# A change to a kernel

A Trainium2 kernel in raw Bass. Each change is traced through the code before it is run; then its result is given, and at the end why.

## The inputs

From the reference program:

~~~python
D_MODEL = 1024
BATCH = 1
SEQ = 256
DEPTH = 2
EPS = 1e-6
HEAD_DIM = 64
ROPE_THETA = 10000.0
BLOCK = 128
SWA_HEADS = 8
SWA_KV_HEADS = 2
SWA_WINDOW = BLOCK
DSA_HEADS = 8
DSA_KV_HEADS = 2
IDX_HEADS = 4
IDX_DIM = 64
DSA_TOPK = 256
RET_HEADS = 4
RET_KEY_DIM = 64
RET_VAL_DIM = 128
RET_CHUNK = 128
POOL_WINDOWS = (2, 4, 8, 16)
POOL_GROUP_DIM = 128
N_BRANCH = 4
BRANCH_WIDTH = 512
MEM_LEN = 256
X_HEADS = 4
X_HEAD_DIM = D_MODEL // X_HEADS
D_FF = (7 * D_MODEL) // 2
N_EXPERTS = 8
TOP_K = 2
IN_SIZES = (
    SWA_HEADS * HEAD_DIM, SWA_KV_HEADS * HEAD_DIM, SWA_KV_HEADS * HEAD_DIM,
    DSA_HEADS * HEAD_DIM, DSA_KV_HEADS * HEAD_DIM, DSA_KV_HEADS * HEAD_DIM,
    IDX_HEADS * IDX_DIM, IDX_DIM, IDX_HEADS,
    RET_HEADS * RET_KEY_DIM, RET_HEADS * RET_KEY_DIM, RET_HEADS * RET_VAL_DIM, RET_HEADS * RET_VAL_DIM,
    len(POOL_WINDOWS) * POOL_GROUP_DIM,
    N_BRANCH * D_MODEL,
)
D_IN = sum(IN_SIZES)
kernel_name = "hybrid_gated_parallel_mixer_block"
def setup_inputs(seed: int = 0) -> dict:
    key = jax.random.key(seed)
    ks = jax.random.split(key, 24)
    f32 = jnp.float32
    n_dense = (DEPTH + 1) // 2
    n_moe = DEPTH // 2
    n_pool = len(POOL_WINDOWS)
    xw = X_HEADS * X_HEAD_DIM
    def dense(k, shape, fan_in):
        return jax.random.normal(k, shape, f32) * (fan_in ** -0.5)
    def gain(k, shape, scale=0.02):
        return 1.0 + scale * jax.random.normal(k, shape, f32)
    return {
        "x": jax.random.normal(ks[0], (BATCH, SEQ, D_MODEL), f32),
        "mem": jax.random.normal(ks[1], (BATCH, MEM_LEN, D_MODEL), f32),
        "positions": jnp.arange(SEQ, dtype=jnp.int32)[None, :]
        + jax.random.randint(ks[2], (BATCH, 1), 0, 1024, dtype=jnp.int32),
        "norm_mix": gain(ks[3], (DEPTH, D_MODEL)),
        "w_in": dense(ks[4], (DEPTH, D_MODEL, D_IN), D_MODEL),
        "attn_sink": 0.5 * jax.random.normal(ks[5], (DEPTH, SWA_HEADS), f32),
        "w_branch": dense(ks[6], (DEPTH, N_BRANCH, BRANCH_WIDTH, D_MODEL), BRANCH_WIDTH),
        "w_out": dense(ks[7], (DEPTH, D_MODEL, D_MODEL), D_MODEL),
        "pool_w": dense(ks[8], (DEPTH, n_pool, POOL_GROUP_DIM, POOL_GROUP_DIM), POOL_GROUP_DIM),
        "pool_scale": gain(ks[9], (DEPTH, n_pool * POOL_GROUP_DIM), 0.1),
        "norm_cross": gain(ks[10], (DEPTH, D_MODEL)),
        "norm_mem": gain(ks[11], (DEPTH, D_MODEL)),
        "w_xq": dense(ks[12], (DEPTH, D_MODEL, xw), D_MODEL),
        "w_xkv": dense(ks[13], (DEPTH, D_MODEL, 2 * xw), D_MODEL),
        "w_xo": dense(ks[14], (DEPTH, xw, D_MODEL), xw),
        "norm_ffn": gain(ks[15], (DEPTH, D_MODEL)),
        "dense_w_gu": dense(ks[16], (n_dense, D_MODEL, 2 * D_FF), D_MODEL),
        "dense_w_down": dense(ks[17], (n_dense, D_FF, D_MODEL), D_FF),
        "router_w": dense(ks[18], (n_moe, D_MODEL, N_EXPERTS), D_MODEL),
        "moe_w_gu": dense(ks[19], (n_moe, N_EXPERTS, D_MODEL, 2 * D_FF), D_MODEL),
        "moe_w_down": dense(ks[20], (n_moe, N_EXPERTS, D_FF, D_MODEL), D_FF),
        "norm_final": gain(ks[21], (D_MODEL,)),
    }
def setup_inputs(seed=0):
    import zlib
    import numpy as np
    out = dict(_drawn_inputs(seed))
    spreads = {}
    factors = {'attn_sink': 4.372, 'norm_cross': 2.667, 'norm_final': 2.747}
    for name, (base, spread) in spreads.items():
        noise = np.random.default_rng([zlib.crc32(name.encode()), seed]).standard_normal(out[name].shape)
        drawn = base * np.exp(spread * noise) if base else spread * noise
        out[name] = __import__('jax').numpy.asarray(drawn.astype(out[name].dtype))
    for name, factor in factors.items():
        out[name] = (out[name] * factor).astype(out[name].dtype)
    return out
~~~

## The kernel

This version passes the check below. Parts that the changes do not touch are left out, as marked.

~~~python
import math
from contextlib import ExitStack
import numpy as np
import concourse.bass as bass
from concourse import mybir
F32 = mybir.dt.float32
F32R = mybir.dt.float32r
I32 = mybir.dt.int32
U32 = mybir.dt.uint32
ALU = mybir.AluOpType
ACT = mybir.ActivationFunctionType
AX = mybir.AxisListType
P = 128
EPS = 1e-6
ROPE_THETA = 10000.0
HEAD_DIM = 64
# ... lines 17 to 30 left out
SLOTS = 6
CYCLE = 6
LEAD = 5
# ... lines 34 to 36 left out
UNIT = 512
XUNITS = 4
XW = [1024, 1024, 1024, 512]
# ... lines 40 to 44 left out
def plan_chunks():
# ... lines 46 to 48 left out
        for half in range(2):
# ... lines 50 to 55 left out
    order = []
    for c in chunks:
        if c.name in ("pu", "xo0"):
            pair = by_name["idx" if c.name == "pu" else "xo1"]
            order += [(c, 0), (pair, 0), (c, 1), (pair, 1)]
        elif c.name not in ("idx", "xo1"):
            order += [(c, i) for i in range(c.blocks)]
    for n, (c, i) in enumerate(order):
# ... lines 64 to 73 stand in the diff
    def at(self, turn, step):
        return turn * len(self.steps) + (self.steps.index(step) + 1)
GROUPS = ["a0", "a1", "b0", "b1"]
def plan_job():
    order = [(w, 0, i) for w in "gu" for i in range(pieces(0))]
# ... lines 79 to 100 left out
def build(nc, x_in, mem_in, positions, norm_mix, w_in, attn_sink, w_branch, w_out, pool_w, pool_scale,
          norm_cross, norm_mem, w_xq, w_xkv, w_xo, norm_ffn, dense_w_gu, dense_w_down, router_w,
          moe_w_gu, moe_w_down, norm_final, out):
    DEPTH, D = norm_mix.shape
    T = x_in.shape[1]
# ... lines 106 to 119 stand in the diff
    assert len(DENSE) == FFN_BLOCKS and sum(XW) == F and 2 * max(XW) <= 4 * UNIT
    assert len(JOB) % CYCLE == 0 and len(JOB) % EXPERT_LO == 0
    assert MIX_BLOCKS % CYCLE == 0 and FFN_BLOCKS % CYCLE == 0 and CYCLE == SLOTS
    SMALL = [small_uses(layer) for layer in range(DEPTH)]
    small_bank = [{name: i % 4 for i, name in enumerate(uses)} for uses in SMALL]
    ctx = ExitStack()
    with ctx:
# ... lines 127 to 132 left out
        def sem(name):
            return ctx.enter_context(nc.semaphore(name))
# ... lines 135 to 137 left out
        stat0 = sb("stat0", [P, 2, 8, T], F32R)
        stat1 = sb("stat1", [P, 2, 8, T], F32R)
        raw, low_in_place = sb_shared("raw", [P, SLOTS, 4, UNIT], "low_in_place", [P, SLOTS, 4, UNIT])
        w_hi = sb("w_hi", [P, SLOTS, 4, UNIT], F32R)
# ... lines 142 to 148 left out
        area_a, area_b = area[:, 0:2048], area[:, 2048:4096]
        expert_lo4 = area_low[:, 1024:3072]
        gate, gate_low = sb_shared("gate", [P, NT, 512], "gate_low", [P, NT * 512])
# ... lines 152 to 154 left out
        ident = sb("ident", [P, P])
# ... lines 156 to 175 left out
        rs_ffn = sb("rs_ffn", [P, NT])
# ... lines 177 to 190 left out
        def view(area, lo, *shape):
            n = int(np.prod(shape))
            names = "abcd"[:len(shape)]
            pat = f"p ({' '.join(names)}) -> p {' '.join(names)}"
            return area[:, lo:lo + n].rearrange(pat, **dict(zip(names, shape)))
# ... lines 196 to 208 left out
        kT_hi, qT_hi = view(expert_lo3, 0, 8, T), view(expert_lo3, 8 * T, 8, T)
        kT_lo, qT_lo = view(tok_low, 0, 8, T), view(expert_lo1, 0, 8, T)
        v_hi = view(expert_lo2, 0, NT, D)
        v_lo = [view(gate_low, 0, NT, 512), view(expert_lo3, 8 * T, NT, 512)]
# ... lines 213 to 220 stand in the diff
        choice_pick = view(flat_heads, 3072, 2 * NT, P)
        last_pick_t = view(expert_lo3, 3584, NT, P)
        y_first_hi = expert_lo3[:, 2048:2560]
# ... lines 224 to 257 left out
        bank = [ctx.enter_context(nc.psum_tensor(f"bank{i}", [P, 512], F32)) for i in range(8)]
        def acc(c, t):
            return bank[2 * c.parity + t]
# ... lines 261 to 274 left out
        raw_landed = [sem(f"raw_landed{i}") for i in range(SLOTS)]
# ... lines 276 to 278 left out
        lo_done = sem("lo_done")
        block_used = sem("block_used")
# ... lines 281 to 292 left out
        norm_dve = Signal(sem("norm_dve"), [f"{n} {s}" for n in norm_names for s in ("sq", "inv")])
# ... lines 294 to 319 left out
        soft_dve = {g: Signal(sem(f"soft_dve_{g}"), ["max", "sunk", "shift", "sink shift", "total", "inv"]
# ... lines 321 to 323 left out
        soft_act = {g: Signal(sem(f"soft_act_{g}"), ["exp"] + (["sink exp"] if g[0] == "a" else [])) for g in GROUPS}
        ret_act = Signal(sem("ret_act"), ["squares", "root"])
# ... lines 326 to 337 stand in the diff
        ffn_hi = Signal(sem("ffn_hi"), ["hi"])
        ffn_lo = Signal(sem("ffn_lo"), ["lo"])
# ... lines 340 to 347 left out
        gate_ready = Signal(sem("gate_ready"), ["gate"])
# ... lines 349 to 356 left out
        gather_full = Signal(sem("gather_full"), ["low", "high"])
        gather_hi = Signal(sem("gather_hi"), ["low", "high"])
        gather_lo = Signal(sem("gather_lo"), ["low", "high"])
# ... lines 360 to 374 left out
        def number(b):
            return b[0] * CYCLE + b[1]
        def slot(b):
            return b[1] % SLOTS
        def landed_at(b):
            return (b[0] + (b[1] // SLOTS + 1)) * 16
        def expert_width(b):
            return 4 * UNIT
        def expert_raw(b):
            return raw[:, slot(b), :, :].rearrange("p a n -> p (a n)")[:, 0:expert_width(b)]
        def expert_hi(b):
# ... lines 386 to 401 stand in the diff
        def job_base(j):
            return j * JOB_6 + EXPERTS_BASE
        def chunk_source(name, i, layer):
            rows = slice(i * 512, (i + 1) * 512)
# ... lines 406 to 418 left out
            if name.startswith("up"):
                branch, half = "ABCD".index(name[2]), int(name[3])
                return w_branch[layer, branch, :, half * 512:(half + 1) * 512].rearrange("(k p) n -> p k n", p=P)
            if name in TURNED:
                lo = int(name[-1]) * 256
# ... lines 424 to 436 stand in the diff
                row = v * XW[0] + i * 2 * P
                return moe_w_down[0, bass.ds(e, 1), row:row + 2 * P, :].rearrange("a (k p) n -> p (a k) n", p=P)
            col = v * XW[0] + "gu".index(which) * F
            rows = D // pieces(v)
# ... lines 441 to 455 left out
        def used_at(b):
            return number(b) + (1 + SLOTS)
        def chunk_at(layer, name):
            return used_at(chunk_block(layer, CH[name], CH[name].blocks - 1))
        def gain_at(layer, kind, k):
# ... lines 461 to 467 stand in the diff
            return i == pieces(v) - 1
        def sel_of(t):
# ... lines 470 to 478 left out
        def f32_of(ap):
            return ap.bitcast(F32)
        @block.sync
        def _(sp):
            def start(dst, src, landed=inputs_landed):
                sp.dma_start(dst, src).then_inc(landed, 16)
            def load_block(b, src, width=UNIT):
                sp.wait_ge(block_used, number(b) + 1)
                sp.dma_start(raw[:, slot(b), :, 0:width], src).then_inc(raw_landed[slot(b)], 16)
            def load_expert(e, o, base, after_use=False):
                b = (base, o)
                if after_use:
                    sp.wait_ge(block_used, number(b) + 1)
                else:
                    sp.wait_ge(lo_done, number(b) + 1)
                sp.dma_start(expert_raw(b).rearrange("p (k n) -> p k n", n=XW[JOB[o][1]] if JOB[o][0] != "d" else D),
                             expert_source(e, o)).then_inc(raw_landed[slot(b)], 16)
# ... lines 496 to 506 stand in the diff
                    sp.wait_ge(block_used, number((0, n)) + 1)
                    sp.dma_start(raw[0:64, n % SLOTS, :, :], rows[0]).then_inc(raw_landed[n % SLOTS], 16)
                    sp.dma_start(raw[64:128, n % SLOTS, :, :], rows[1]).then_inc(up_landed[half], 16)
                elif c.name == "kv":
                    load_block((0, n), chunk_source("kv", i, layer), 256)
                    sp.dma_start(raw[:, n % SLOTS, :, 256:512], chunk_source("kv second", i, layer)).then_inc(kv_landed[i], 16)
                elif c.name in TURNED:
                    sp.wait_ge(block_used, number((0, n)) + 1)
                    sp.dma_start(turned_view(raw, (0, n)), chunk_source(c.name, i, layer)).then_inc(raw_landed[n % SLOTS], 16)
# ... lines 516 to 672 left out
                gp.wait_ge(gather_full.sem, gather_full.at(j - 1, "high"))
# ... lines 674 to 690 left out
        def _(act):
# ... lines 692 to 699 left out
            def hi_planned(n):
                if n >= len(PLANNED):
                    expert_hi_of((EXPERTS_BASE, n - len(PLANNED)))
                    return
                layer, c, i = PLANNED[n]
                if layer == "dense":
                    hi((0, n))
                    return
                if c.name == "kv":
                    act.wait_ge(kv_landed[i], (layer + 1) * 16)
                if c.name[:3] in ("upA", "upB"):
                    act.wait_ge(up_landed[int(c.name[3])], (2 * layer + "AB".index(c.name[2]) + 1) * 16)
                hi((0, n), c.n)
# ... lines 713 to 850 left out
            def work(layer, name, i):
# ... lines 852 to 969 left out
                elif at == ("xo1", 1):
# ... lines 971 to 973 left out
                    else:
# ... lines 975 to 979 left out
                        act.activation(part_logits[:, :], bank[0][:, 0:T], ACT.Copy).then_inc(groups_copied, 1)
                        root_of_mean(norm_act, norm_dve, layer, "ffn sq")
            def router_rows(name, q):
                act.wait_ge(small_full.sem, full_at(1, name))
                for i, k in enumerate((2 * q, 2 * q + 1)):
# ... lines 985 to 1017 stand in the diff
                if which == "g" and last_piece(v, i):
                    act.wait_ge(block_used, used_at((job_base(j), o)))
                    if v or not first:
                        act.wait_ge(ffn_hid.sem, ffn_hid.at(turn - 1, "hid"))
# ... lines 1022 to 1026 left out
                elif first and (which, v, i) == ("d", 1, 1):
                    act.wait_ge(tables_full, 1)
                    act.activation(last_pick_t, bank[4][:, P:P + T].rearrange("p (t n) -> p t n", t=NT), ACT.Copy).then_inc(last_pick_turned, 1)
# ... lines 1030 to 1035 left out
                elif (which, v, i) == ("d", XUNITS - 1, 1):
# ... lines 1037 to 1039 left out
                    act.wait_ge(gate_ready.sem, gate_ready.at(j, "gate"))
                    if not first:
                        act.wait_ge(y_stored, j * 16)
                    act.activation(y_first_hi if last else y_sb[:, 0:512], bank[6][:, :], ACT.Copy,
                                   scale=gate_now[:, 0:1]).then_inc(y_first_copied.sem, 1)
# ... lines 1045 to 1047 left out
                act.wait_ge(ffn_tr.sem, ffn_tr.at(turn, "tr"))
# ... lines 1049 to 1101 left out
            for layer in range(DEPTH):
                for c, i in ORDER:
# ... lines 1104 to 1106 left out
                    if layer == 0:
                        first_layer_extras(c.name, i)
                    if c.name not in TURNED and (layer, c.name, i) != (DEPTH - 1, "xo1", 1):
# ... lines 1110 to 1117 stand in the diff
            hi_planned(len(PLANNED) - 1 + LEAD)
            for q in range(4):
                first_gathered(q)
# ... lines 1121 to 1131 left out
            act.activation(rt[:, 0:1], ss[:, 0:1], ACT.Sqrt, bias=eps_sb[:, 0:1], scale=1.0 / D).then_inc(ends_act.sem, 1)
# ... lines 1133 to 1136 left out
            act.activation(rt[:, 1:2], ss[:, 1:2], ACT.Sqrt, bias=rrs[:, 0, 0:1], scale=1.0 / D).then_inc(ends_act.sem, 1)
            act.wait_ge(ends_dve.sem, ends_dve.at(0, "inv1"))
            for half in range(2):
                cols = slice(half * 512, (half + 1) * 512)
# ... lines 1141 to 1144 left out
        def _(dve):
            def lo(b, width=UNIT):
# ... lines 1147 to 1149 left out
            def lo_planned(n):
                if n >= len(PLANNED):
                    return
                layer, c, i = PLANNED[n]
                lo((0, n), UNIT if layer == "dense" else c.n)
# ... lines 1155 to 1348 left out
                dve.wait_ge(sig.sem, sig.at(layer, "inv"))
# ... lines 1350 to 1370 left out
                dve.wait_ge(ret_dve.sem, ret_dve.at(layer, "inv"))
# ... lines 1372 to 1440 left out
            def turned_low(layer, name):
                n = int(name[-1])
                high, low = (kT_hi, kT_lo) if name[1] == "k" else (qT_hi, qT_lo)
                dve.wait_ge(turned_hi.sem, turned_hi.at(layer, name))
                dve.tensor_tensor(low[:, 2 * n:2 * n + 2, :], turned_sums[:, n % 2, :, :], f32_of(high[:, 2 * n:2 * n + 2, :]),
                                  ALU.subtract).then_inc(turned_lo.sem, 1)
# ... lines 1447 to 1457 left out
            def work_of(layer, name, i):
                at = (name, i)
                if at == ("pu", 0):
# ... lines 1461 to 1467 stand in the diff
                elif at == ("bq", 0):
                    if layer == 0:
# ... lines 1470 to 1606 left out
            def router_rows(name, q):
                dve.wait_ge(small_full.sem, full_at(1, name))
                for i, k in enumerate((2 * q, 2 * q + 1)):
# ... lines 1610 to 1650 stand in the diff
                if which == "u" and last_piece(v, i):
                    dve.wait_ge(ffn_silu.sem, ffn_silu.at(turn, "silu"))
                    dve.wait_ge(block_used, used_at((job_base(j), o)))
                    if v or not first:
                        dve.wait_ge(ffn_tr.sem, ffn_tr.at(turn - 1, "tr"))
# ... lines 1656 to 1661 left out
                elif (which, v, i) == ("d", 1 if first else 0, 3):
# ... lines 1663 to 1666 left out
                    dve.tensor_copy(gate_now[:, :], slot_gate[:, bass.ds(j, 1)]).then_inc(gate_ready.sem, 1)
# ... lines 1668 to 1677 left out
            def expert_turned(turn, v):
                dve.wait_ge(ffn_hi.sem, ffn_hi.at(turn, "hi"))
                for h in range(XW[v] // 512):
                    tiles = slice(4 * h, 4 * h + 4)
# ... lines 1682 to 1838 left out
            for kt in range(4):
# ... lines 1840 to 1843 left out
                ins.then_inc(lo_done if kt == 3 else first_lo, 1)
# ... lines 1845 to 1855 left out
            for layer in range(DEPTH):
                for c, i in ORDER:
# ... lines 1858 to 1860 left out
                    work_of(layer, c.name, i)
                    if c.name not in TURNED:
                        lo_planned(layer * LAYER_BLOCKS + c.numbers[i] + LEAD)
# ... lines 1864 to 1872 stand in the diff
                first_gathered(q)
            expert_job(0, True)
# ... lines 1875 to 1884 left out
            dve.tensor_scalar(rrs[:, 0, 0:1], rss[:, 0, 0:1], 1.0 / D, EPS, ALU.mult, ALU.add).then_inc(ends_dve.sem, 1)
# ... lines 1886 to 1891 left out
            for half in range(2):
                cols = slice(half * 512, (half + 1) * 512)
# ... lines 1894 to 1899 left out
        def _(pe):
            def product(dst, stationary, k, cols, b, low, kt, n, start, stop):
                x_hi, x_lo = stationary[:, 0, k, cols], stationary[:, 1, k, cols]
                wh, wl = w_hi[:, slot(b), kt, 0:n], low[:, kt, 0:n]
# ... lines 1904 to 1906 left out
            def consume(b, stationary, k0, dsts, n, first, last, low=in_place_lo, between=None, signal_rows=False):
                opening = number(b) == 0
                if not opening:
                    pe.wait_ge(lo_done, number(b) + (1 + SLOTS))
                for t, dst in enumerate(dsts):
                    if t and between is not None:
                        between()
                    for kt in range(4):
                        if opening and t == 0:
                            opening_piece(kt)
                        ins = product(dst[:, 0:n], stationary, k0 + kt, slice(t * P, (t + 1) * P), b, low(b), kt, n,
                                      first and kt == 0, last and kt == 3)
                    if t == 0 and signal_rows:
                        ins.then_inc(first_rows, 1)
                ins.then_inc(block_used, 1)
# ... lines 1922 to 1934 left out
            def emptied(layer, name):
                pe.wait_ge(bank_sem(layer, name), emptied_at(layer, name))
# ... lines 1937 to 2044 left out
            def cross_scores(layer, i):
                for t in range(NT):
                    b = opened(layer, f"xs{t}{i}")
                    for j in range(2):
                        for d in range(2):
                            k, rows, dst = 2 * (2 * i + j) + d, slice(t * P, (t + 1) * P), b[:, j * T:(j + 1) * T]
# ... lines 2051 to 2059 left out
            def cross_outs(layer, i):
# ... lines 2061 to 2063 left out
                for h in (2 * i, 2 * i + 1):
                    b = opened(layer, f"xt{h}")
                    for d in range(2):
                        for k in range(2):
                            dst = b[:, d * T:(d + 1) * T].rearrange("p (t n) -> p t n", t=NT)
                            high = v_hi[:, k, h * T + d * P:h * T + (d + 1) * P]
# ... lines 2070 to 2074 left out
                    ins.then_inc(small_full.sem, 1)
            def feed_rows(layer, half):
                released(layer, f"xo{half}")
# ... lines 2078 to 2084 stand in the diff
                at = (name, i)
                if at == ("pu", 0) and layer == 0:
                    pe.wait_ge(x_landed[2], 16)
# ... lines 2088 to 2093 left out
            def after(layer, name, i):
# ... lines 2095 to 2097 left out
                elif at == ("idx", 0) and layer == 0:
                    pe.wait_ge(more_landed, 4 * 16)
                    b = opened(0, "gains")
                    pe.transpose(b[:, 0:56], more_rows, ident[0:56, 0:56]).then_inc(small_full.sem, 1)
# ... lines 2102 to 2214 left out
            def stationary_of(name):
                if name.startswith("up"):
                    return stat1, (0 if name[2] in "DA" else 4)
# ... lines 2218 to 2223 stand in the diff
                for k0 in (0, 4):
                    if k0 and c.name == "xk0":
# ... lines 2226 to 2240 stand in the diff
                at = CHUNKS.index(c)
                if at >= 2 and i == 0:
                    released(layer, CHUNKS[at - 2].name)
                stationary, k0 = stationary_of(c.name)
                if c.name in TURNED:
                    turned_products(layer, c, chunk_block(layer, c, i), stationary)
                    after(layer, c.name, i)
                    return
                consume(chunk_block(layer, c, i), stationary, k0 + 4 * i, [acc(c, t) for t in range(NT)], c.n,
# ... lines 2250 to 2290 stand in the diff
                    x_hi, x_lo = stationary[:, 0, k0 + k, cols], stationary[:, 1, k0 + k, cols]
                    for h, dst in enumerate(dsts):
                        at = slice((k * len(dsts) + h) * 512, (k * len(dsts) + h) * 512 + 512)
# ... lines 2294 to 2297 left out
                ins.then_inc(block_used, 1)
            def last_products(b, dsts, stationary, k0, cols, ktiles):
                wh, wl = expert_hi(b), expert_low(b)
                for h, dst in enumerate(dsts):
                    for k in range(ktiles):
                        x_hi, x_lo = stationary[:, 0, k0 + k, cols], stationary[:, 1, k0 + k, cols]
# ... lines 2304 to 2307 left out
                    ins.then_inc(block_used if h else y_first_full.sem, 1)
# ... lines 2309 to 2313 left out
                        pe.wait_ge(ffn_silu.sem, ffn_silu.at(turn - 1, "silu"))
# ... lines 2315 to 2323 left out
                    pe.wait_ge(gather_lo.sem, gather_lo.at(j, "high"))
                elif (which, v, i) == ("g", 0, 2):
                    pe.wait_ge(gather_lo.sem, gather_lo.at(j, "high"))
                elif which == "u" and i == 0 and (v or not first):
                    pe.wait_ge(ffn_hid.sem, ffn_hid.at(turn - 1, "hid"))
                elif which == "d" and i == 0:
                    pe.wait_ge(ffn_lo.sem, ffn_lo.at(turn, "lo"))
# ... lines 2331 to 2339 left out
                    two, ktiles = 2 * "gu".index(which), KD // pieces(v)
# ... lines 2341 to 2357 left out
                    pe.wait_ge(ffn_lo.sem, ffn_lo.at(turn + 1, "lo"))
# ... lines 2359 to 2363 left out
                pe.wait_ge(ffn_hid.sem, ffn_hid.at(turn, "hid"))
# ... lines 2365 to 2454 left out
~~~

## The check

Each version is built for the chip and then run in the instruction-level simulator with its race detector on. The run must end, and the outputs must be finite and agree with the reference within bounds. A version can fail by a data race, a semaphore race, a deadlock, NaN or inf, wrong values, a read of memory that it has not written, or a refusal by the build. The simulator fills memory that was never written with NaN and refuses most reads of bytes that still belong to an earlier tile.

## Change 1, to the kernel above

~~~diff
--- before.py
+++ after.py
@@ -64,10 +64,10 @@
         c.numbers[i] = n
     return chunks, order
 def plan_dense(units):
-    order = [("g", 0, 0), ("u", 0, 0), ("g", 0, 1), ("u", 0, 1)]
+    order = [("g", 0), ("u", 0)]
     for u in range(1, units):
-        order += [(w, u, i) for w in "gu" for i in range(2)] + [("d", u - 1, i) for i in range(2)]
-    return order + [("d", units - 1, i) for i in range(2)]
+        order += [("g", u), ("u", u), ("d", u - 1)]
+    return order + [("d", units - 1)]
 class Signal:
     def __init__(self, sem, steps):
         self.sem, self.steps = sem, list(steps)
@@ -106,14 +106,14 @@
     NT = T // P
     KD = D // P
     E, F = moe_w_down.shape[1], moe_w_down.shape[2]
-    UNITS = F // UNIT
+    UNITS = F // 256
     JOBS_MAX = E + 3
-    assert NT == 2 and KD == 8 and UNITS == 7 and E == 8 and DEPTH == 2
+    assert NT == 2 and KD == 8 and UNITS == 14 and E == 8 and DEPTH == 2
     CHUNKS, ORDER = plan_chunks()
     CH = {c.name: c for c in CHUNKS}
     DENSE = plan_dense(UNITS)
     JOB = plan_job()
-    UNIT_BLOCKS = 6
+    UNIT_BLOCKS = 3
     MIX_BLOCKS = len(ORDER)
     FFN_BLOCKS = UNITS * UNIT_BLOCKS
     LAYER_BLOCKS = MIX_BLOCKS + FFN_BLOCKS
@@ -213,8 +213,10 @@
         x_probs_hi = view(area_low, 2048, NT, 8, P)
         x_probs_lo = [view(expert_lo3, 4 * i * T, NT, 4, P) for i in range(2)]
         merged = tok
-        hid = view(area_a, 0, NT, 512)
-        silu_g = view(area_b, 0, NT, 512)
+        sum_g, sum_u = view(area_a, 0, 2, T), view(area_a, 512, 2, T)
+        silu_g, hid = view(area_b, 0, 2, T), view(area_b, 512, 2, T)
+        flat_gate = gate[:, :, :].rearrange("p t n -> p (t n)")
+        spread, all_ones, scale_row = view(flat_gate, 0, NT, P), view(flat_gate, 256, P), view(flat_gate, 512, T)
         flat_heads = heads_t[:, :, :].rearrange("p a t -> p (a t)")
         y_sb = view(flat_heads, 2048, D)
         pick = view(flat_heads, 3072, NT, P)
@@ -326,12 +328,17 @@
         ret_dve = Signal(sem("ret_dve"), ["inv"])
         up_added = Signal(sem("up_added"), [f"{b}{h}" for b in "CAB" for h in range(2)])
         xsoft_dve = Signal(sem("xsoft_dve"), [f"{s}{i}" for i in range(2) for s in ("max", "shift0", "shift", "inv", "normed")])
-        dense_tr = Signal(sem("dense_tr"), ["tr"])
+        dense_sum = Signal(sem("dense_sum"), ["g", "u"])
+        dense_scaled = Signal(sem("dense_scaled"), ["g"])
         dense_silu = Signal(sem("dense_silu"), ["silu"])
         dense_hid = Signal(sem("dense_hid"), ["hid"])
         dense_hi = Signal(sem("dense_hi"), ["hi"])
         dense_lo = Signal(sem("dense_lo"), ["lo"])
         dense_acc = Signal(sem("dense_acc"), ["half0", "half1"])
+        dense_half = sem("dense_half")
+        scales_spread = sem("scales_spread")
+        scales_full = sem("scales_full")
+        scales_copied = sem("scales_copied")
         ffn_tr = Signal(sem("ffn_tr"), ["tr"])
         ffn_silu = Signal(sem("ffn_silu"), ["silu"])
         ffn_hid = Signal(sem("ffn_hid"), ["hid"])
@@ -386,16 +393,16 @@
             return w_hi[:, slot(b), :, :].rearrange("p a n -> p (a n)")[:, 0:expert_width(b)]
         def expert_low(b):
             return expert_lo_bufs[b[1] % EXPERT_LO][:, 0:expert_width(b)]
-        def turned_view(buffer, b):
-            return buffer[:, slot(b), :, :].rearrange("p a n -> p (a n)").rearrange("p (k n) -> p k n", n=256)
+        def turned_view(buffer, b, n=256):
+            return buffer[:, slot(b), :, :].rearrange("p a n -> p (a n)").rearrange("p (k n) -> p k n", n=n)
         def in_place_lo(b):
             return low_in_place[:, slot(b), :, :]
         def plus(b, k):
             return (b[0], b[1] + k)
         def chunk_block(layer, c, i):
             return (0, layer * LAYER_BLOCKS + c.numbers[i])
-        def dense_block(which, u, i):
-            return (0, MIX_BLOCKS + DENSE.index((which, u, i)))
+        def dense_block(which, u):
+            return (0, MIX_BLOCKS + DENSE.index((which, u)))
         PLANNED = ([(0, c, i) for c, i in ORDER] + [("dense", step, None) for step in DENSE]
                    + [(1, c, i) for c, i in ORDER])
         EXPERTS_BASE = LAYER_6 + MIX_6
@@ -424,13 +431,11 @@
                 return {"k": w_xkv, "q": w_xq}[name[1]][layer, :, lo:lo + 256].rearrange("(k p) n -> p k n", p=P)
             lo = int(name[-1]) * 512
             return w1({"out": w_out, "xkv": w_xkv, "xo": w_xo}[name[:-1]], lo, 512)
-        def gu_source(w, e, unit, which, i):
-            col = unit * UNIT + which * F
-            return w[bass.ds(e, 1), i * 512:(i + 1) * 512, bass.ds(col, UNIT)].rearrange(
-                "a (k p) n -> p (a k) n", p=P)
-        def down_source(w, e, unit, half):
-            return w[bass.ds(e, 1), bass.ds(unit * UNIT, UNIT), half * 512:(half + 1) * 512].rearrange(
-                "a (k p) n -> p (a k) n", p=P)
+        def dense_source(which, u):
+            if which == "d":
+                return dense_w_down[0, u * 256:(u + 1) * 256, :].rearrange("(k p) n -> p k n", p=P)
+            col = u * 256 + "gu".index(which) * F
+            return dense_w_gu[0, :, col:col + 256].rearrange("(k p) n -> p k n", p=P)
         def expert_source(e, o):
             which, v, i = JOB[o]
             if which == "d":
@@ -461,7 +466,7 @@
             col = ("mix", "cross", "mem", "ffn").index(kind) * 16 + layer * 8 + k
             return gains[:, col:col + 1]
         def hidden_t(part, u):
-            return stat1[:, part, 4 * (u % 2):4 * (u % 2) + 4, :]
+            return stat1[:, part, 2 * (u % 4):2 * (u % 4) + 2, :]
         def expert_hid_t(part, v):
             return stat1[:, part, 0:2 * pieces(v), (v % 2) * P:(v % 2) * P + P]
         def last_piece(v, i):
@@ -496,11 +501,10 @@
             def load_planned(n):
                 layer, c, i = PLANNED[n]
                 if layer == "dense":
-                    which, u, j = c
-                    if which == "d":
-                        load_block((0, n), down_source(dense_w_down, 0, u, j))
-                    else:
-                        load_block((0, n), gu_source(dense_w_gu, 0, u, "gu".index(which), j))
+                    which, u = c
+                    sp.wait_ge(block_used, number((0, n)) + 1)
+                    sp.dma_start(turned_view(raw, (0, n), D if which == "d" else 256), dense_source(which, u)
+                                 ).then_inc(raw_landed[n % SLOTS], 16)
                 elif c.name[:3] in ("upA", "upB"):
                     branch, half = "ABCD".index(c.name[2]), int(c.name[3])
                     rows = w_branch[layer, branch, :, half * 512:(half + 1) * 512].rearrange("(g m d) n -> g d m n", g=2, d=64)
@@ -985,33 +989,28 @@
                     ins = act.activation(feed_t[:, k, :], small(1, name)[:, i * T:(i + 1) * T], ACT.Copy,
                                          scale=gain_at(1, "ffn", k))
                 ins.then_inc(bank_sem(1, name), 1)
-            def dense_work(which, u, i):
-                if (which, u, i) == ("u", 0, 0):
+            def dense_work(which, u):
+                if (which, u) == ("g", 0):
                     split_gain(0, "f2", stat0, "ffn", 2)
                     split_gain(0, "f3", stat0, "ffn", 3)
                     norm_scale(0, "ffn", tok)
-                if which == "g" and i == 1:
+                elif which == "g":
+                    dense_silu_of(u)
+                elif which == "u":
                     if u == 0:
-                        act.wait_ge(norm_dve.sem, norm_dve.at(0, "ffn inv"))
-                    else:
-                        act.wait_ge(dense_hid.sem, dense_hid.at(u - 1, "hid"))
-                    act.wait_ge(block_used, used_at(dense_block("g", u, 1)))
-                    for t in range(NT):
-                        ins = act.activation(silu_g[:, t, :], bank[t][:, :], ACT.Silu, scale=rs_ffn[:, t:t + 1])
-                    ins.then_inc(dense_silu.sem, 1)
-                    if u:
-                        hidden_turned(u - 1, 4)
-                if (which, u, i) == ("d", UNITS - 2, 1):
-                    hidden_turned(UNITS - 1, 0)
-                if (which, u, i) == ("d", UNITS - 1, 1):
+                        dense_silu_of(0)
+                    act.wait_ge(dense_hid.sem, dense_hid.at(u, "hid"))
+                    if u >= 4:
+                        act.wait_ge(block_used, used_at(dense_block("d", u - 4)))
+                    act.activation(hidden_t(0, u), hid, ACT.Copy).then_inc(dense_hi.sem, 1)
+                elif u == UNITS - 1:
                     split_gain(1, "h0", stat0, "mix", 0)
                     split_gain(1, "h1", stat0, "mix", 1)
-            def hidden_turned(u, first):
-                act.wait_ge(dense_tr.sem, dense_tr.at(u, "tr"))
-                for t in range(NT):
-                    src = bank[first + t][:, :].rearrange("p (k n) -> p k n", k=4)
-                    ins = act.activation(hidden_t(0, u)[:, :, t * P:(t + 1) * P], src, ACT.Copy)
-                ins.then_inc(dense_hi.sem, 1)
+            def dense_silu_of(u):
+                act.wait_ge(dense_scaled.sem, dense_scaled.at(u, "g"))
+                if u:
+                    act.wait_ge(dense_hid.sem, dense_hid.at(u - 1, "hid"))
+                act.activation(silu_g, sum_g, ACT.Silu).then_inc(dense_silu.sem, 1)
             def expert_work(j, o, first, last):
                 which, v, i = JOB[o]
                 turn = j * XUNITS + v
@@ -1110,8 +1109,11 @@
                         hi_planned(layer * LAYER_BLOCKS + c.numbers[i] + LEAD)
                 if layer == 0:
                     for n, step in enumerate(DENSE):
+                        if step[1]:
+                            hi_planned(MIX_BLOCKS + n + LEAD)
                         dense_work(*step)
-                        hi_planned(MIX_BLOCKS + n + LEAD)
+                        if not step[1]:
+                            hi_planned(MIX_BLOCKS + n + LEAD)
             act.wait_ge(norm_dve.sem, norm_dve.at(1, "ffn inv"))
             act.activation(tok[:, 0, :], x[:, 0, :], ACT.Copy, scale=rs_ffn[:, 0:1])
             act.activation(tok[:, 1, :], x[:, 1, :], ACT.Copy, scale=rs_ffn[:, 1:2]).then_inc(tokens_act, 1)
@@ -1461,7 +1463,7 @@
                     if layer:
                         split_gain(layer, "h2", stat0, "mix", 2)
                         split_gain(layer, "h3", stat0, "mix", 3)
-                        dve.wait_ge(dense_acc.sem, dense_acc.at(UNITS - 1, "half1"))
+                        dve.wait_ge(dense_acc.sem, dense_acc.at(0, "half1"))
                         scale_of_rows(x, k_tok, rs_mix, norm_dve, norm_act, layer, "mix ")
                 elif at == ("idx", 1):
                     rotate(layer, "idx")
@@ -1610,41 +1612,74 @@
                     ins = dve.tensor_scalar(feed_t[:, k, :], small(1, name)[:, i * T:(i + 1) * T],
                                             gain_at(1, "ffn", k), None, ALU.mult)
                 ins.then_inc(bank_sem(1, name), 1)
-            def hidden_split(u, first):
+            def dense_sums(which, u):
+                dve.wait_ge(block_used, used_at(dense_block(which, u)))
+                if u and which == "g":
+                    dve.wait_ge(dense_silu.sem, dense_silu.at(u - 1, "silu"))
+                for j in range(2):
+                    ins = dve.tensor_reduce((sum_g if which == "g" else sum_u)[:, j, :],
+                                            bank[2 * "gu".index(which) + j][:, :].rearrange("p (a n) -> p n a", a=2), AX.X, ALU.add)
+                ins.then_inc(dense_sum.sem, 1)
+            def dense_scale(u):
+                dve.wait_ge(dense_sum.sem, dense_sum.at(u, "g"))
+                dve.tensor_tensor(sum_g, sum_g, scale_row.rearrange("p (a n) -> p a n", a=1).broadcast_to([P, 2, T]), ALU.mult
+                                  ).then_inc(dense_scaled.sem, 1)
+            def dense_hidden(u):
+                dve.wait_ge(dense_sum.sem, dense_sum.at(u, "u"))
+                dve.wait_ge(dense_silu.sem, dense_silu.at(u, "silu"))
+                dve.tensor_tensor(hid, silu_g, sum_u, ALU.mult).then_inc(dense_hid.sem, 1)
+            def dense_low(u):
                 dve.wait_ge(dense_hi.sem, dense_hi.at(u, "hi"))
-                for t in range(NT):
-                    cols = slice(t * P, (t + 1) * P)
-                    src = bank[first + t][:, :].rearrange("p (k n) -> p k n", k=4)
-                    ins = dve.tensor_tensor(hidden_t(1, u)[:, :, cols], src, f32_of(hidden_t(0, u)[:, :, cols]), ALU.subtract)
-                ins.then_inc(dense_lo.sem, 1)
-            def dense_work(which, u, i):
-                if (which, u, i) == ("u", 0, 0):
+                dve.tensor_tensor(hidden_t(1, u), hid, f32_of(hidden_t(0, u)), ALU.subtract).then_inc(dense_lo.sem, 1)
+            def dense_residual(half):
+                for t in range(NT):
+                    xs = x[:, t, half * 512:(half + 1) * 512]
+                    ins = dve.scalar_tensor_tensor(out=xs, in0=bank[4 + 2 * half + t][:, :], scalar=rs_ffn[:, t:t + 1], in1=xs,
+                                                   op0=ALU.mult, op1=ALU.add)
+                ins.then_inc(dense_acc.sem, 1)
+            def dense_work(which, u, n):
+                if (which, u) == ("g", 0):
                     split_gain(0, "f2", stat0, "ffn", 2)
                     split_gain(0, "f3", stat0, "ffn", 3)
                     dve.wait_ge(acc_free[CH["xo1"].parity].sem, acc_free[CH["xo1"].parity].at(0, "xo1"))
                     scale_of_rows(x, tok, rs_ffn, norm_dve, norm_act, 0, "ffn ")
-                if which == "g" and i == 1 and u:
-                    hidden_split(u - 1, 4)
-                if which == "u" and i == 1:
-                    dve.wait_ge(dense_silu.sem, dense_silu.at(u, "silu"))
-                    dve.wait_ge(block_used, used_at(dense_block("u", u, 1)))
-                    if u:
-                        dve.wait_ge(dense_tr.sem, dense_tr.at(u - 1, "tr"))
+                    dve.memset(all_ones, 1.0)
                     for t in range(NT):
-                        ins = dve.scalar_tensor_tensor(out=hid[:, t, :], in0=bank[2 + t][:, :], scalar=rs_ffn[:, t:t + 1],
-                                                       in1=silu_g[:, t, :], op0=ALU.mult, op1=ALU.mult)
-                    ins.then_inc(dense_hid.sem, 1)
-                if which == "d":
-                    if (u, i) == (UNITS - 2, 1):
-                        hidden_split(UNITS - 1, 0)
-                    if (u, i) == (UNITS - 1, 1):
+                        ins = dve.tensor_scalar(spread[:, t, :], ident[:, :], rs_ffn[:, t:t + 1], None, ALU.mult)
+                    ins.then_inc(scales_spread, 1)
+                    lo_planned(n)
+                    dense_sums("g", 0)
+                elif (which, u) == ("u", 0):
+                    dense_sums("u", 0)
+                    dve.wait_ge(scales_full, 1)
+                    dve.tensor_copy(scale_row, bank[4][:, 0:T]).then_inc(scales_copied, 1)
+                    dve.wait_ge(scales_copied, 1)
+                    dense_scale(0)
+                    dense_hidden(0)
+                    lo_planned(n)
+                elif which == "g":
+                    dense_sums("g", u)
+                    dense_scale(u)
+                    if u == 1:
+                        dense_low(0)
+                    lo_planned(n)
+                elif which == "u":
+                    dense_sums("u", u)
+                    dense_hidden(u)
+                    if u == UNITS - 1:
+                        dense_low(u)
+                    lo_planned(n)
+                else:
+                    if u + 1 < UNITS - 1:
+                        dense_low(u + 1)
+                    elif u == UNITS - 1:
+                        dve.wait_ge(dense_half, 1)
+                        dense_residual(0)
                         split_gain(1, "h0", stat0, "mix", 0)
                         split_gain(1, "h1", stat0, "mix", 1)
-                    dve.wait_ge(block_used, used_at(dense_block("d", u, i)))
-                    for t in range(NT):
-                        xs = x[:, t, i * 512:(i + 1) * 512]
-                        ins = dve.tensor_tensor(xs, xs, bank[4 + 2 * i + t][:, :], ALU.add)
-                    ins.then_inc(dense_acc.sem, 1)
+                        dve.wait_ge(block_used, used_at(dense_block("d", u)))
+                        dense_residual(1)
+                    lo_planned(n)
             def expert_work(j, o, first, last):
                 which, v, i = JOB[o]
                 turn = j * XUNITS + v
@@ -1864,9 +1899,8 @@
                     if (layer, c.name, i) != (DEPTH - 1, "xo1", 1):
                         first_expert_lows(layer * LAYER_BLOCKS + c.numbers[i])
                 if layer == 0:
-                    for n, step_ in enumerate(DENSE):
-                        dense_work(*step_)
-                        lo_planned(MIX_BLOCKS + n + LEAD)
+                    for n, (which, u) in enumerate(DENSE):
+                        dense_work(which, u, MIX_BLOCKS + n + LEAD)
             route()
             first_expert_lows(len(PLANNED) - 1)
             for q in range(4):
@@ -2078,7 +2112,7 @@
                 rows_t(layer, f"f{2 * half}", x, 2 * half)
                 rows_t(layer, f"f{2 * half + 1}", x, 2 * half + 1)
             def mix_rows(half):
-                pe.wait_ge(dense_acc.sem, dense_acc.at(UNITS - 1, f"half{half}"))
+                pe.wait_ge(dense_acc.sem, dense_acc.at(0, f"half{half}"))
                 rows_t(1, f"h{2 * half}", x, 2 * half)
                 rows_t(1, f"h{2 * half + 1}", x, 2 * half + 1)
             def within(layer, name, i):
@@ -2218,6 +2252,17 @@
                 if name[:2] in ("xk", "xo"):
                     return stat1, 0
                 return stat0, 0
+            def turned_half(dsts, wh, wl, moving, k0):
+                for j, dst in enumerate(dsts):
+                    cols = slice(j * P, (j + 1) * P)
+                    whole, high = dst[:, :].rearrange("p (a n) -> p a n", a=2), dst[:, 0:T]
+                    steps = [(part, k) for part in ((0, 1) if k0 == 0 else (1, 0)) for k in range(k0, k0 + 4)]
+                    for part, k in steps:
+                        if part:
+                            ins = pe.matmul(high, wl[:, k, cols], moving[:, 0, k, :], start=False, stop=False)
+                        else:
+                            ins = pe.matmul(whole, wh[:, k, cols], moving[:, 0:2, k, :], start=(k == 0), stop=(k == KD - 1))
+                return ins
             def turned_products(layer, c, b, moving):
                 pe.wait_ge(lo_done, number(b) + (1 + SLOTS))
                 wh, wl = turned_view(w_hi, b), turned_view(low_in_place, b)
@@ -2226,15 +2271,7 @@
                         pe.wait_ge(mem_split.sem, mem_split.at(layer, "6"))
                     elif k0 and c.name == "xq0":
                         emptied(layer, "c3")
-                    for j in range(2):
-                        cols = slice(j * P, (j + 1) * P)
-                        whole, high = acc(c, j)[:, :].rearrange("p (a n) -> p a n", a=2), acc(c, j)[:, 0:T]
-                        steps = [(part, k) for part in ((0, 1) if k0 == 0 else (1, 0)) for k in range(k0, k0 + 4)]
-                        for part, k in steps:
-                            if part:
-                                ins = pe.matmul(high, wl[:, k, cols], moving[:, 0, k, :], start=False, stop=False)
-                            else:
-                                ins = pe.matmul(whole, wh[:, k, cols], moving[:, 0:2, k, :], start=(k == 0), stop=(k == KD - 1))
+                    ins = turned_half([acc(c, j) for j in range(2)], wh, wl, moving, k0)
                 ins.then_inc(block_used, 1)
             def mix_block(layer, c, i):
                 ready(layer, c.name, i)
@@ -2250,41 +2287,71 @@
                         i == 0, i == c.blocks - 1, between=lambda: within(layer, c.name, i),
                         signal_rows=(layer, c.name, i) == (DEPTH - 1, "xo1", 1))
                 after(layer, c.name, i)
-            def turn_hidden(u, first):
-                pe.wait_ge(dense_hid.sem, dense_hid.at(u, "hid"))
-                for t in range(NT):
-                    for k in range(4):
-                        ins = pe.transpose(bank[first + t][:, k * P:(k + 1) * P], hid[:, t, k * P:(k + 1) * P], ident[:, :])
-                ins.then_inc(dense_tr.sem, 1)
-            def dense_within(which, u, i):
-                if (which, u, i) == ("d", UNITS - 2, 1):
-                    turn_hidden(UNITS - 1, 0)
-                elif (which, u, i) == ("d", UNITS - 1, 1):
-                    mix_rows(0)
-            def dense_unit_block(which, u, i):
-                b = dense_block(which, u, i)
-                if which == "d":
-                    if i == 0:
+            def dense_turned(which, u, k0):
+                b, two = dense_block(which, u), 2 * "gu".index(which)
+                wh, wl = turned_view(w_hi, b), turned_view(low_in_place, b)
+                return turned_half([bank[two], bank[two + 1]], wh, wl, stat0, k0)
+            def dense_down(u, h, tiles):
+                b = dense_block("d", u)
+                wh, wl = turned_view(w_hi, b, D), turned_view(low_in_place, b, D)
+                cols = slice(h * 512, (h + 1) * 512)
+                for t in tiles:
+                    rows, dst = slice(t * P, (t + 1) * P), bank[4 + 2 * h + t][:, :]
+                    for k in range(2):
+                        x_hi, x_lo = hidden_t(0, u)[:, k, rows], hidden_t(1, u)[:, k, rows]
+                        first, last = u == 0 and k == 0, u == UNITS - 1 and k == 1
+                        pe.matmul(dst, x_hi, wh[:, k, cols], start=first, stop=False)
+                        pe.matmul(dst, x_hi, wl[:, k, cols], start=False, stop=False)
+                        ins = pe.matmul(dst, x_lo, wh[:, k, cols], start=False, stop=last)
+                return ins
+            def dense_ready(which, u):
+                pe.wait_ge(lo_done, number(dense_block(which, u)) + (1 + SLOTS))
+            def dense_first_units():
+                emptied(0, "f1")
+                dense_ready("g", 0)
+                dense_turned("g", 0, 0)
+                feed_rows(0, 1)
+                dense_ready("u", 0)
+                dense_turned("u", 0, 0)
+                emptied(0, "f3")
+                dense_turned("g", 0, 4).then_inc(block_used, 1)
+                dense_turned("u", 0, 4).then_inc(block_used, 1)
+                pe.wait_ge(scales_spread, 1)
+                for t in range(NT):
+                    ins = pe.matmul(bank[4][:, t * P:(t + 1) * P], all_ones, spread[:, t, :], start=True, stop=True)
+                ins.then_inc(scales_full, 1)
+            def dense_last_units():
+                a, z, both = UNITS - 2, UNITS - 1, range(NT)
+                pe.wait_ge(dense_lo.sem, dense_lo.at(a, "lo"))
+                dense_ready("d", a)
+                dense_down(a, 0, both)
+                dense_down(a, 1, [0])
+                pe.wait_ge(dense_lo.sem, dense_lo.at(z, "lo"))
+                dense_ready("d", z)
+                dense_down(z, 0, both).then_inc(dense_half, 1)
+                dense_down(a, 1, [1]).then_inc(block_used, 1)
+                dense_down(z, 1, [0])
+                mix_rows(0)
+                dense_down(z, 1, [1]).then_inc(block_used, 1)
+            def dense_unit_block(which, u):
+                if u == 0 and which != "d":
+                    if which == "g":
+                        dense_first_units()
+                elif which == "d":
+                    if u == UNITS - 2:
+                        dense_last_units()
+                    elif u < UNITS - 2:
+                        if u == 0:
+                            pe.wait_ge(scales_copied, 1)
                         pe.wait_ge(dense_lo.sem, dense_lo.at(u, "lo"))
-                    if u:
-                        pe.wait_ge(dense_acc.sem, dense_acc.at(u - 1, f"half{i}"))
-                    consume(b, stat1, 4 * (u % 2), [bank[4 + 2 * i + t] for t in range(NT)], UNIT, True, True,
-                            between=lambda: dense_within(which, u, i))
-                    return
-                if u and i == 0:
-                    if which == "g":
-                        pe.wait_ge(dense_silu.sem, dense_silu.at(u - 1, "silu"))
-                    else:
-                        pe.wait_ge(dense_hid.sem, dense_hid.at(u - 1, "hid"))
-                if u == 0 and which == "g":
-                    emptied(0, "f3" if i else "f1")
-                consume(b, stat0, 4 * i, [bank[2 * "gu".index(which) + t] for t in range(NT)], UNIT, i == 0, i == 1)
-                if which == "g" and i == 1 and u:
-                    if u >= 2:
-                        pe.wait_ge(dense_acc.sem, dense_acc.at(u - 2, "half0"))
-                    turn_hidden(u - 1, 4)
-                if (which, u, i) == ("g", 0, 0):
-                    feed_rows(0, 1)
+                        dense_ready("d", u)
+                        dense_down(u, 0, range(NT))
+                        dense_down(u, 1, range(NT)).then_inc(block_used, 1)
+                else:
+                    pe.wait_ge(dense_sum.sem, dense_sum.at(u - 1, which))
+                    dense_ready(which, u)
+                    dense_turned(which, u, 0)
+                    dense_turned(which, u, 4).then_inc(block_used, 1)
             def expert_products(b, dsts, stationary, k0, cols, ktiles, first, last):
                 wh, wl = expert_hi(b), expert_low(b)
                 for k in range(ktiles):
~~~

### Trace

1. Hunks in order.
- `plan_dense` drops the half index: g/u/d per 256-wide unit.
- `UNITS` 7 → 14, `UNIT_BLOCKS` 6 → 3.
- New views: `sum_g`, `sum_u` (area_a), `silu_g`, `hid` (area_b), and `spread`, `all_ones`, `scale_row` in `gate`.
- `dense_tr` goes. `dense_sum`, `dense_scaled`, `dense_half`, `scales_spread`, `scales_full`, `scales_copied` arrive.
- `turned_view` gains `n`; `dense_block` and `dense_source` take two indices; `hidden_t` becomes four buffers of two k rows in stat1.
- Loader: one DMA per block into `turned_view`.
- ACT: silu from SBUF, `hidden_t(0,u)` from `hid`, `hi_planned` moved ahead of work for u > 0.
- DVE: sums, scale, hidden, low, residual. Waits on `dense_acc` use turn 0.
- PE: `turned_half` factored out, `dense_down` accumulates in banks 4..7 over all units, special first and last units.

2. Counts. F = 3584, so 3584/256 = 14. DENSE has 2 + 13·3 + 1 = 42 entries, and FFN_BLOCKS = 14·3 = 42, as 7·6 was. 42 % 6 = 0. Slots and `EXPERTS_BASE` stay.

3. Shapes. A g source of 1024 rows by 256 gives [128, 8, 256]; `turned_view(...,256)` on 2048 elements gives the same. A d source of 256 rows by 1024 gives [128, 2, 1024], matching n = D. Gate columns: spread 0..255, all_ones 256..383, scale_row 512..767, all within 1024. sum_g takes 0..511 of area_a and sum_u 512..1023; silu_g and hid split area_b likewise. No overlap.

4. Arithmetic. `whole` holds w_hi·x_hi and w_hi·x_lo side by side, and `high` adds w_lo·x_hi. The reduce over `"p (a n) -> p n a"` adds both halves. Only k = 0, part 0 has start. In the second half the low part goes first with start=False, onto bits already set. The gate sum is multiplied by the token scale before silu, while the up sum stays unscaled. `dense_residual` applies `rs_ffn[:, t]` at the end, with tokens on partitions there. The algebra holds. `all_ones` as stationary gives sum over k of spread[k,n], which is the scale of token n on every row.

5. Is bank 4 safe? Two start=True matmuls write columns 0..127 and 128..255. The Trainium skill's PSUM page says start clears bits over the bank, not data, so the first half survives. DVE copies after `wait_ge(scales_full, 1)`, and PE enters d0 only after `pe.wait_ge(scales_copied, 1)`. Earlier f2/f3 readers of the small banks precede `scales_spread` in DVE's order. This closes.

6. Banks 0..3. PE at g1 waits `dense_sum.at(0,"g")` = 1, at u1 waits 2, at g7 waits 13, at u13 waits 26. DVE sends each only after reading both banks. No bank meets a new write while being reduced.

7. Hidden buffers. u = 0..3 fill stat1 rows 0..7 after xo1 is consumed. u = 4 waits for d0 used; u = 13 waits for d9. `hid` is overwritten at u = 1 after `dense_low(0)` in g1, at u = 2 after `dense_low(1)` in d0, and at u = 13 after `dense_low(12)` in d11. Each low waited for ACT's `dense_hi`. ACT writes silu_g for u after `dense_hid.at(u-1)`. DVE rewrites sum_g after `dense_silu.at(u-1)`. All ordered.

8. Deadlock, first trips. PE finishes g0 and u0 together, needing f3 and lows already planned five ahead. DVE at g0 sends `scales_spread`, then lo(5), which needs ACT hi(5) and block -1 used. At u0 DVE waits `scales_full`, sends scaled and waits for silu 0; ACT supplies that before its hi(6). At g1 ACT does hi(7), needing u0 used, which PE sent. Progress continues.

9. Middle trip, u = 6. ACT's hi before g6 needs the preceding d4 used. PE's d4 needs `dense_lo` 4, sent in DVE's d3 step. No cycle.

10. Last trip. PE at d12 needs lo of unit 13, sent in DVE's u13 step before its lo_planned. That step needs hid 13 and ACT's hi 13; ACT's preceding hi needs only g13 used. Then z on banks 4,5 gives `dense_half`, then d12 used, z on bank 6, `mix_rows(0)` on `dense_acc` = 1, z on bank 7 and d13 used. DVE sends half0 after `dense_half` alone, and half1 = 2 after d13. Every bank receives a before z, so start and stop sit right.

11. Operands of the scale matmul. `gate` stands beside a "low" partner, as raw does beside low_in_place, so fp32 for all_ones and spread is likely; the declaration of dtypes inside `sb_shared` is left out. GpSimd touches none of the new PSUM reads.

12. New readers of `rs_ffn`. DVE now runs `scale_of_rows(x, tok, rs_ffn, ...)`, then `dve.memset(all_ones, 1.0)`, then `tensor_scalar(spread[:, t, :], ident, rs_ffn[:, t:t + 1], ...)`. Which wait covers that scalar read? In the passing code the first reader was ACT after `act.wait_ge(norm_dve.sem, norm_dve.at(0, "ffn inv"))`, and DVE's own read came after `dense_silu`, so it inherited that wait. The diff deletes the ACT wait and adds none on DVE. The other same-engine reads do have one: `dve.wait_ge(scales_copied, 1)` before `scale_row`, and `dense_sum` before `dense_scale`.

13. Does program order suffice? The Trainium skill's VectorE page says the DRAIN does not make a same-engine read-after-write safe, a `[P,1]` scalar operand being its case. The memset between is an intervening op, measured as hiding the staleness on silicon, but it is not a semaphore a race detector can count. Only a wait or an explicit drain at the end of `scale_of_rows` would order it, and its body is left out. The old structure did not require one there.

14. Steps 2 to 10 close the remaining waits. Unseen users of `UNITS` or `dense_acc` cannot be judged. Net five more semaphores is small against the 256 on the core, of which some are reserved. The weakest access is the read of `rs_ffn` into `spread`, where a printed wait vanished and no printed wait replaces it. The forecast is a data race there, with a pass if `scale_of_rows` itself waits for "inv".

Verdict before the run: it fails with a data race (chance of passing: 50 in 100).

### Result

The version passed the check. It also gave the right result on a Trainium2 chip.

## Why change 1 passed

A near version deadlocked:

~~~text
DeadlockException: Deadlock detected!
simulate(): machine quiescent with 11 timeline(s) still parked — deadlock:
  Core 0: DVE waits for ACT, ACT waits for DVE.
  The program has branches, so an instruction said to be still to come may never run.
  Core 0: DVE is stuck at I-4255 (TensorTensor, kernel.py:1150): hi_done (Sem124) is 66 and must be >= 67. ACT I-2049 (Activation, kernel.py:699) would add 1, but comes 2 instructions after I-2046, where ACT is stuck; 221 more instructions would add to it.
[cut]
~~~

From that version to this one:

~~~diff
--- before.py
+++ after.py
@@ -1656,9 +1656,11 @@
                     dve.wait_ge(scales_copied, 1)
                     dense_scale(0)
+                    dense_hidden(0)
                     lo_planned(n)
-                    dense_hidden(0)
                 elif which == "g":
                     dense_sums("g", u)
                     dense_scale(u)
+                    if u == 1:
+                        dense_low(0)
                     lo_planned(n)
                 elif which == "u":
@@ -1900,6 +1902,4 @@
                     for n, (which, u) in enumerate(DENSE):
                         dense_work(which, u, MIX_BLOCKS + n + LEAD)
-                        if (which, u) == ("u", 1):
-                            dense_low(0)
             route()
             first_expert_lows(len(PLANNED) - 1)
~~~

The easiest break is the u0 step, where ACT and DVE each wait for the other. ACT runs `dense_work(*step)` before `hi_planned` when `step[1]` is 0. In it ACT waits `dense_hid.at(0, "hid")`, and only then produces the high half of planned block `MIX_BLOCKS` + 6.

DVE's `lo_planned(n)` in that step is for the same block and needs that high half. So `dense_hidden(0)` must come before `lo_planned(n)`, as it does here: hid, then ACT's copy and high half, then DVE's low.

The near version had `lo_planned(n)` first. Its message fits: DVE stands at a TensorTensor for `hi_done` 67 with 66 reached, and ACT's I-2049, which would add 1, lies behind I-2046. I-2046 is likely the `dense_hid` wait; the message does not name it. The rule comes from the code and the message: an engine stuck on a wait cannot reach its later increment.

For u > 0 ACT plans the high half before its work, so there DVE may take `dense_hidden` and `lo_planned` in either order. `dense_low(0)` in the g1 step also reads `hid` before `dense_hidden(1)` overwrites it.

The trace in hindsight. The forecast built on steps 12 to 14 went wrong. Step 12 rightly noted that the ACT wait on "ffn inv" was deleted, and step 14 rightly said that "no printed wait replaces it". The DVE section does print `dve.wait_ge(sig.sem, sig.at(layer, "inv"))`, but `norm_dve` names its steps `f"{n} {s}"`, such as "ffn inv", so a plain "inv" cannot be that signal's step. The run found no race, so the read is ordered, likely by a wait inside `scale_of_rows`, whose body is left out. Step 14 named that way to pass but still forecast a race from lines it could not see.

Step 13's "The old structure did not require one there" was asserted about an unseen body.

Step 8 visited the real place and rightly put ACT's silu before hi(6). It never said that ACT's hi(6) also sits behind `dense_hid.at(0, "hid")`, nor that `dense_hidden(0)` stands before `lo_planned(n)` on DVE. The remaining counts, such as 42 blocks and the waits 1, 2, 13 and 26, recount correctly.

To carry over. When two in-order engines exchange both work results and prefetched blocks, write out for each step where each one's prefetch stands relative to its waits, above all in a first step ordered differently from the rest. Before forecasting a race from a deleted wait, check whether the helper called just before the read is printed; if it is not, its wait is unknown, not missing.
